# A change to a kernel

A Trainium2 kernel in Tile. Each change is traced through the code before it is run; then its result is given, and at the end why.

## The inputs

From the reference program:

~~~python
D_MODEL = 1024
BATCH = 1
SEQ = 256
DEPTH = 2
CHUNK = 64
Q_BLOCK = 128
N_MIXERS = 2
N_MLA_LAYERS = (DEPTH + 1) // 2
N_FOX_LAYERS = DEPTH // 2
D_FF = 256 * ((8 * D_MODEL // 3 + 255) // 256)
PLE_DIM = 256
MLA_HEADS = 8
MLA_NOPE = 128
MLA_ROPE = 64
MLA_V = 128
MLA_Q_LORA = 256
MLA_KV_LORA = 128
ROPE_THETA = 10000.0
FOX_HEADS = 8
FOX_HEAD_DIM = 128
NORM_EPS = 1e-6
NEG_INF = -1e30
kernel_name = "hybrid_mla_fox_macaron_trunk"
_drawn_inputs = setup_inputs
def setup_inputs(seed: int = 0) -> dict:
    key = jax.random.key(seed)
    ks = jax.random.split(key, 20)
    f32 = jnp.float32
    def dense(k, shape, fan_in):
        return jax.random.normal(k, shape, f32) * (fan_in ** -0.5)
    def gain(k, shape):
        return 1.0 + 0.05 * jax.random.normal(k, shape, f32)
    x = jax.random.normal(ks[0], (BATCH, SEQ, D_MODEL), f32)
    p = jax.random.normal(ks[1], (DEPTH, BATCH, SEQ, PLE_DIM), f32)
    offset = jax.random.randint(ks[2], (BATCH, 1), 0, 4096, dtype=jnp.int32)
    positions = (offset + jnp.arange(SEQ, dtype=jnp.int32)[None, :]).astype(jnp.int32)
    ffn_norm = gain(ks[3], (DEPTH, 2, D_MODEL))
    ffn_w_in = dense(ks[4], (DEPTH, 2, D_MODEL, 2 * D_FF), D_MODEL)
    ffn_w_out = dense(ks[5], (DEPTH, 2, D_FF, D_MODEL), D_FF)
    mix_norm = gain(ks[6], (DEPTH, D_MODEL))
    mla_w_down = dense(ks[7], (N_MLA_LAYERS, D_MODEL, MLA_Q_LORA + MLA_KV_LORA + MLA_ROPE), D_MODEL)
    mla_q_norm = gain(ks[8], (N_MLA_LAYERS, MLA_Q_LORA))
    mla_w_uq = dense(ks[9], (N_MLA_LAYERS, MLA_Q_LORA, MLA_HEADS * (MLA_NOPE + MLA_ROPE)), MLA_Q_LORA)
    mla_kv_norm = gain(ks[10], (N_MLA_LAYERS, MLA_KV_LORA))
    mla_w_ukv = dense(ks[11], (N_MLA_LAYERS, MLA_KV_LORA, MLA_HEADS * (MLA_NOPE + MLA_V)), MLA_KV_LORA)
    mla_w_o = dense(ks[12], (N_MLA_LAYERS, MLA_HEADS * MLA_V, D_MODEL), MLA_HEADS * MLA_V)
    fox_hd = FOX_HEADS * FOX_HEAD_DIM
    fox_w_in = dense(ks[13], (N_FOX_LAYERS, D_MODEL, 3 * fox_hd + FOX_HEADS), D_MODEL)
    fox_w_in = fox_w_in.at[..., 3 * fox_hd:].multiply(0.1)
    fox_b_f = jax.random.uniform(ks[14], (N_FOX_LAYERS, FOX_HEADS), f32, minval=1.0, maxval=6.0)
    fox_w_o = dense(ks[15], (N_FOX_LAYERS, fox_hd, D_MODEL), fox_hd)
    ple_norm = gain(ks[16], (DEPTH, D_MODEL))
    ple_w_gate = dense(ks[17], (DEPTH, D_MODEL, D_MODEL), D_MODEL)
    ple_w_proj = dense(ks[18], (DEPTH, PLE_DIM, D_MODEL), PLE_DIM)
    final_norm = gain(ks[19], (D_MODEL,))
    return {"x": x, "p": p, "positions": positions,
            "ffn_norm": ffn_norm, "ffn_w_in": ffn_w_in, "ffn_w_out": ffn_w_out,
            "mix_norm": mix_norm,
            "mla_w_down": mla_w_down, "mla_q_norm": mla_q_norm, "mla_w_uq": mla_w_uq,
            "mla_kv_norm": mla_kv_norm, "mla_w_ukv": mla_w_ukv, "mla_w_o": mla_w_o,
            "fox_w_in": fox_w_in, "fox_b_f": fox_b_f, "fox_w_o": fox_w_o,
            "ple_norm": ple_norm, "ple_w_gate": ple_w_gate, "ple_w_proj": ple_w_proj,
            "final_norm": final_norm}
def setup_inputs(seed=0):
    import zlib
    import numpy as np
    out = dict(_drawn_inputs(seed))
    spreads = {}
    factors = {'mla_q_norm': 8.0, 'mla_kv_norm': 4.619, 'ple_norm': 90.645}
    for name, (base, spread) in spreads.items():
        noise = np.random.default_rng([zlib.crc32(name.encode()), seed]).standard_normal(out[name].shape)
        drawn = base * np.exp(spread * noise) if base else spread * noise
        out[name] = __import__('jax').numpy.asarray(drawn.astype(out[name].dtype))
    for name, factor in factors.items():
        out[name] = (out[name] * factor).astype(out[name].dtype)
    return out
~~~

## The kernel

This version passes the check below. Parts that the changes do not touch are left out, as marked.

~~~python
import math
from fractions import Fraction
import numpy as np
import concourse.bass as bass
import concourse.tile as tile
from concourse import mybir
from concourse._compat import with_exitstack
from concourse.masks import make_identity
F32 = mybir.dt.float32
F32R = mybir.dt.float32r
BF16 = mybir.dt.bfloat16
I32 = mybir.dt.int32
AF = mybir.ActivationFunctionType
ALU = mybir.AluOpType
AX = mybir.AxisListType
P = 128
D = 1024
T = 256
KD = D // P
FF = 2816
KF = FF // P
H = 8
EPS = 1e-6
NEG = -1e30
G = 96
ROPE = 64
MLA_SCALE = 192.0 ** -0.5
FOX_SCALE = 128.0 ** -0.5
G_FFN = 0
G_MIX = 32
G_PLE = 48
G_FIN = 64
G_Q = 72
G_KV = 74
GAINS = 80
FV = (H + D) // 3
MLA_FILLS = {(6, 1): 3, (7, 1): 4, (8, 0): 1, (8, 1): 5, (9, 0): 4, (9, 1): 3, (10, 0): 2, (10, 1): 2}
MLA_HIGHS, MLA_LOWS = (0, 2, 6, 7, 8), (0, 1, 2, 6, 7, 8)
FOX_FILLS = {(8, 0): 4, (8, 1): 7, (9, 0): 6, (9, 1): 5}
PI_IN = 3.1415925
TURN = 2 * Fraction(314159265358979323846264338327950288419716939937510, 10 ** 50)
def _pieces(x, n, bits):
    out = []
    for _ in range(n - 1):
        q = Fraction(2) ** (math.floor(math.log2(x)) - bits + 1)
        out.append(float(x // q * q))
        x -= x // q * q
    return out + [float(np.float32(float(x)))]
class Weights:
    RAW, PAIRS = 4, 7
    def __init__(self, nc, pool, plan):
        self.nc, self.pool, self.plan = nc, pool, plan
        self.got = self.fetched = self.begun = self.loaded = 0
        self.live, self.raws, self.pairs = [], {}, {}
    def raw(self):
        src = self.plan[self.fetched]
        raw = self.pool.tile([P, src.shape[-1]], F32, name="raw", bufs=self.RAW)
        self.raws[self.fetched] = raw
        self.fetched += 1
        return raw, src
    def skip(self, n):
        self.fetched = self.ahead = n
    def fetch(self):
        while self.fetched < min(len(self.plan), max(self.ahead, self.loaded) + self.RAW):
            self.nc.sync.dma_start(*self.raw())
    def pair(self):
        n = self.plan[self.begun].shape[-1]
        self.pairs[self.begun] = [self.pool.tile([P, n], F32R, name=x, bufs=self.PAIRS) for x in ("whi", "wlo")]
        self.begun += 1
        return self.pairs[self.begun - 1]
    def high(self, i, c):
        self.nc.scalar.activation(self.pairs[i][0][:, c], self.raws[i][:, c], AF.Copy)
    def low(self, i, c):
        hi, lo = self.pairs[i]
        self.nc.vector.tensor_sub(lo[:, c], self.raws[i][:, c], hi[:, c].bitcast(F32))
    def begin(self):
        if self.begun < min(len(self.plan), min(self.live, default=self.got) + self.PAIRS):
            hi, _ = self.pair()
            self.high(self.begun - 1, slice(0, hi.shape[-1]))
            return True
    def pump(self, n=1, ahead=2):
        for _ in range(n):
            while self.begun < self.loaded + ahead and self.begin():
                pass
            if self.loaded == self.begun:
                return
            i = self.loaded
            self.low(i, slice(0, self.plan[i].shape[-1]))
            del self.raws[i]
            self.loaded += 1
            self.fetch()
    def catch_up(self, n=PAIRS - 3):
        if self.loaded < self.got + n:
            self.pump()
    def get(self, n=1):
        ids = list(range(self.got, self.got + n))
        self.got += n
        self.live += ids
        while self.loaded < self.got:
            self.pump()
        return [(i, *self.pairs.pop(i)) for i in ids]
    def done(self, *ws):
        for w in ws:
            self.live.remove(w[0])
@with_exitstack
def trunk(ctx, tc, xT, xt, pT, pos, freq, bf, lead0, lead1, ffn_in, ffn_out, w_down, w_uq, w_ukv, mla_o,
          fox_qk, fox_v, fox_o, ple_gate, ple_proj, ple_rows, gain_row, out):
    nc = tc.nc
    const = ctx.enter_context(tc.tile_pool(name="const", bufs=1))
    wp = ctx.enter_context(tc.tile_pool(name="wp", bufs=1))
    big = ctx.enter_context(tc.tile_pool(name="big", bufs=1))
    act = ctx.enter_context(tc.tile_pool(name="act", bufs=2))
    work = ctx.enter_context(tc.tile_pool(name="work", bufs=2))
    psum = ctx.enter_context(tc.tile_pool(name="psum", bufs=7, space=bass.MemoryType.PSUM))
    psm = ctx.enter_context(tc.tile_pool(name="psm", bufs=1, space=bass.MemoryType.PSUM))
    plan = []
    def plan_ffn(i):
        plan.extend(ffn_in[0, c] for c in range(0 if i else KD // 2))
        plan.extend(ffn_in[i, c] for c in range(0 if i else 4, 2 * KF))
        for d in range(KD):
            plan.extend(ffn_out[i, d, :, a * P:min(a + KD, KF) * P] for a in range(0, KF, KD))
    def plan_ple():
        plan.extend(ple_proj[0, c] for c in range(2))
        plan.extend(ple_gate[d] for d in range(KD))
    plan_ffn(0)
    plan.extend(w_down[c] for c in range(4))
    plan.extend((w_uq[0], w_ukv[0], w_uq[1], w_ukv[1]))
    plan.extend(w_uq[c] for c in range(2, H // 2))
    plan.extend(mla_o[d] for d in range(KD))
    plan_ffn(1)
    plan_ple()
    plan_ffn(2)
    plan.extend(fox_v[c, :, a * FV:min(a + 3, KD) * FV] for c in range(3) for a in range(0, KD, 3))
    plan.extend(fox_qk[c] for c in range(2 * H))
    plan.extend(fox_o[d] for d in range(KD))
    plan_ffn(3)
    plan.extend(ple_proj[1, c] for c in range(2))
    plan.extend(ple_rows[c, k] for c in range(2) for k in range(KD // 2))
    ROW = T + 4 * P
    lead = big.tile([P, 2 * KD + KD * ROW + 2 * D], F32, name="lead", tag="big")
    a, b = 2 * KD + T + 2 * P, 2 * KD + ROW
    nc.sync.dma_start(lead[:, :a], lead0[:, :a])
    nc.scalar.dma_start(lead[:, a:b], lead0[:, a:])
    state = const.tile([P, GAINS + KD * T], F32, name="state")
    g_sb, hT = state[:, :GAINS], state[:, GAINS:].rearrange("p (k t) -> p k t", k=KD)
    ready = const.tile([P, 2], F32, name="ready")
    nc.vector.memset(ready, 0.0)
    def table(f):
        nc.scalar.activation(ready[:, 1:], ready[:, :1], f)
    table(AF.Silu)
    ident = const.tile([P, P], F32, name="ident")
    make_identity(nc, ident)
    ones = const.tile([P, P], F32, name="ones")
    nc.gpsimd.memset(ones, 1.0)
    mhalf = const.tile([P, 2], F32, name="mhalf")
    nc.gpsimd.memset(mhalf, -0.5)
    def tmp(name):
        return work.tile([P, T], F32, name=name, tag="tmp", bufs=5)
    def bank(name, shape=(P, 2, T)):
        return psum.tile(list(shape), F32, name=name, tag="mm")
    W = Weights(nc, wp, plan)
    def split(hi, lo, src):
        nc.scalar.activation(hi, src, AF.Copy)
        rest(hi, lo, src)
    def rest(hi, lo, src):
        nc.vector.tensor_sub(lo, src, hi.bitcast(F32))
    def mm3(ps, w, x, first, last):
        nc.tensor.matmul(ps, w[0], x[0], start=first, stop=False)
        nc.tensor.matmul(ps, w[1], x[0], start=False, stop=False)
        nc.tensor.matmul(ps, w[0], x[1], start=False, stop=last)
    def part(ps, w, x, ks, last=None, at=None):
        last = ks[-1] if last is None else last
        at = at or (lambda k: k * P)
        for k in ks:
            a = at(k)
            hi, lo = (t[:, a:a + P] for t in w[1:])
            if len(ps.shape) == 2:
                mm3(ps, (hi, lo), (x[:, k, 0, :], x[:, k, 1, :]), k == 0, k == last)
            else:
                nc.tensor.matmul(ps, hi, x[:, k], start=k == 0, stop=False)
                nc.tensor.matmul(ps[:, 1, :], lo, x[:, k, 0, :], start=False, stop=k == last)
    def parts(ps):
        return [ps] if len(ps.shape) == 2 else [ps[:, 0, :], ps[:, 1, :]]
    def block(ps, x, within=None, at=5):
        w, = W.get()
        if within:
            part(ps, w, x, range(at), KD - 1)
            within()
            part(ps, w, x, range(at, KD))
        else:
            part(ps, w, x, range(KD))
        W.done(w)
    def blocks(ps, x):
        ws = W.get(len(ps))
        for ks in (range(KD - 2), range(KD - 2, KD - 1), range(KD - 1, KD)):
            for p, w in zip(ps, ws):
                part(p, w, x, ks, KD - 1)
        W.done(*ws)
    class Norm:
        def __init__(self, gain, blocks, dim, tag="u", table=g_sb):
            self.g = table[:, gain:gain + blocks]
            self.dim, self.acc, self.sums = dim, None, None
            self.pair = act.tile([P, blocks, 2, T], F32R, name=tag, bufs=2 if tag == "u" else 1)
        def high(self, b, src, vector=False, cuts=(slice(0, T),)):
            g = self.g[:, b:b + 1]
            for c in cuts:
                if vector:
                    nc.vector.tensor_scalar(self.pair[:, b, 0, c], src[:, c], g, None, op0=ALU.mult)
                else:
                    nc.scalar.activation(self.pair[:, b, 0, c], src[:, c], AF.Copy, scale=g)
        def low(self, b, src, cuts=(slice(0, T),)):
            g = self.g[:, b:b + 1]
            for c in cuts:
                nc.vector.scalar_tensor_tensor(self.pair[:, b, 1, c], src[:, c], g,
                                               self.pair[:, b, 0, c].bitcast(F32), op0=ALU.mult, op1=ALU.subtract)
        def square(self, src, cuts=(slice(0, T),)):
            sq = work.tile([P, T], F32, name="sq", bufs=3)
            for c in cuts:
                nc.scalar.activation(sq[:, c], src[:, c], AF.Square)
            if self.acc is None:
                self.acc = sq
            else:
                new = work.tile([P, T], F32, name="acc", bufs=2)
                nc.gpsimd.tensor_add(new, self.acc, sq)
                self.acc = new
        def last(self, b, src):
            self.high(b, src, True)
            self.low(b, src)
            self.square(src)
        def by_token(self):
            pst = self.sums
            if pst is None:
                pst = psm.tile([P, 2], F32, name="pst", tag="small")
                for t in range(2):
                    nc.tensor.matmul(pst[:, t:t + 1], self.acc[:, t * P:(t + 1) * P], ones[:, :1], start=True,
                                     stop=True)
            v = work.tile([P, 2], F32, name="v")
            nc.vector.tensor_scalar(v, pst, 1.0 / self.dim, EPS, op0=ALU.mult, op1=ALU.add)
            self.rtok = work.tile([P, 2], F32, name="rtok", bufs=3)
            nc.gpsimd.tensor_tensor(self.rtok, v, mhalf, op=ALU.pow)
        def by_column(self):
            pb = psm.tile([P, T], F32, name="pb", tag="small")
            for t in range(2):
                nc.tensor.matmul(pb[:, t * P:(t + 1) * P], self.rtok[:, t:t + 1].to_broadcast([P, P]), ident,
                                 start=True, stop=True)
            self.rb = work.tile([P, T], F32, name="rb", bufs=3)
            nc.scalar.activation(self.rb, pb, AF.Copy)
            self.rb2 = self.rb.rearrange("p (o t) -> p o t", o=1).to_broadcast([P, 2, T])
    def ffn(norm, nxt, then=None, first=None, meanwhile=None, later=None):
        hs = big.tile([P, KF, 2, T], F32R, name="hs", tag="big")
        meanwhile = meanwhile or iter(())
        gu, hid = {}, {}
        def evacuate(c, i, ps):
            two = work.tile([P, 2, T], F32, name="two", tag="pair2", bufs=4)
            nc.vector.tensor_mul(two, ps, norm.rb2)
            gu[c, i] = tmp("gu")
            nc.gpsimd.tensor_add(gu[c, i], two[:, 0, :], two[:, 1, :])
        def hidden(c):
            h = hid.pop(c)
            split(hs[:, c, 0, :], hs[:, c, 1, :], h)
        def gate(c, ps, pumps=1):
            evacuate(c, 0, ps)
            W.pump(pumps)
            if c:
                hidden(c - 1)
            sg = tmp("sg")
            nc.scalar.activation(sg, gu.pop((c, 0)), AF.Silu)
            gu[c, 0] = sg
        def up(c, ps, pumps=1):
            evacuate(c, 1, ps)
            hid[c] = tmp("hid")
            nc.gpsimd.tensor_mul(hid[c], gu.pop((c, 0)), gu.pop((c, 1)))
            W.pump(pumps)
            if c % 2:
                W.catch_up()
            if first and c == 8:
                nc.sync.dma_start(state, xT)
        waits = [(bank("pg"), bank("pu"))]
        if first:
            waits.append((bank("pg"), bank("pu")))
            first([p for ps in waits for p in ps])
        else:
            blocks(waits[0], norm.pair)
            W.pump(2)
        at = len(waits)
        for c in range(at, KF):
            pg = bank("pg")
            block(pg, norm.pair)
            if c == at:
                if not first:
                    norm.by_token()
                W.pump()
            else:
                gate(c, pg)
            pu = bank("pu")
            block(pu, norm.pair)
            if c == at:
                norm.by_column()
# ... lines 299 to 303 left out
        for d in range(KD):
            ps = bank("po")
            for a in range(0, KF, KD):
# ... lines 307 to 309 left out
                if a + KD < KF:
                    W.pump()
                    if d == a == 0:
                        hidden(KF - 1)
                    for _ in range(2):
                        next(meanwhile, None)
            for i in range(2):
                nc.vector.scalar_tensor_tensor(hT[:, d, :], ps[:, i, :], 0.5, hT[:, d, :], op0=ALU.mult, op1=ALU.add)
            if d < KD - 1:
                nxt.high(d, hT[:, d, :])
# ... lines 320 to 334 left out
    def attention(project, score, v, mask, scale, nxt, lag, fills, early, cumq=None):
        late = lag > 2
        os = act.tile([P, H, 2, T], F32R, name="os", tag="u")
# ... lines 338 to 340 left out
        def scores(h):
            ps = bank("psc", (P, 3 * P))
            score(h, (ps[:, :P], ps[:, P:]))
            m = work.tile([P, 2], F32, name="m", bufs=3)
            pr = work.tile([P, 3 * P], F32, name="pr", bufs=4)
# ... lines 346 to 348 left out
            nm = work.tile([P, 2], F32, name="nm", bufs=3)
# ... lines 350 to 352 left out
            else:
                by = scale, scale
                top = work.tile([P, 2], F32, name="top", bufs=3)
                nc.vector.scalar_tensor_tensor(top, m, scale, cumq[:, h, :], op0=ALU.mult, op1=ALU.add)
                nc.vector.tensor_sub(nm, cumq[:, h, :], top)
            den = work.tile([P, 2], F32, name="den", bufs=3)
# ... lines 359 to 361 left out
        def shares(h):
            pr, den = probs[h]
            inv = work.tile([P, 2], F32, name="inv", bufs=3)
            nc.vector.reciprocal(inv, den)
            nc.vector.tensor_scalar(pr[:, :P], pr[:, :P], inv[:, 0:1], None, op0=ALU.mult)
            nc.vector.tensor_scalar(pr[:, P:], pr[:, P:], inv[:, 1:2], None, op0=ALU.mult)
        def turn(h):
            pr, _ = probs.pop(h)
            pt = bank("pt", (P, 3 * P))
            for i in range(3):
                nc.tensor.transpose(pt[:, i * P:(i + 1) * P], pr[:, i * P:(i + 1) * P], ident)
            turned[h] = work.tile([P, 3 * P], F32, name="ptS", bufs=3)
            nc.scalar.activation(turned[h], pt, AF.Copy)
        def values(h):
            p = turned.pop(h)
            po = bank("po", (P, T))
            nc.tensor.matmul(po, v[:, 0, h * P:(h + 1) * P], p[:, :T], start=True, stop=False)
            nc.tensor.matmul(po[:, P:], v[:, 1, h * P:(h + 1) * P], p[:, T:], start=False, stop=True)
            nc.scalar.activation(os[:, h, 0, :], po, AF.Copy)
            lows.append((os[:, h, 0, :], os[:, h, 1, :], po))
        def low():
            while lows:
                rest(*lows.pop())
        ws, pss, upto = {}, {}, {}
        ready = 0
        def fill(d, n):
            if d not in ws:
                ws[d], = W.get()
                pss[d] = bank("ps2", (P, 2, T) if d < KD - 3 else (P, T))
            if upto.setdefault(d, 0) < n:
                part(pss[d], ws[d], os, range(upto[d], n), H - 1)
                upto[d] = n
# ... lines 394 to 423 left out
        for h in range(H + lag):
# ... lines 425 to 444 left out
            elif h in MLA_LOWS:
                W.pump(ahead=0)
            ready = h - lag - late
            fill_some(fills.get((h, 1), 0))
# ... lines 449 to 461 left out
    def keys_values():
        kqv = big.tile([P, 2 * KF, T], F32, name="kqv", tag="big")
        return kqv[:, :24, :], kqv[:, 24:32, :].rearrange("p (t c) n -> p t (c n)", t=2), kqv[:, 32:34, :]
    def mla(norm, nxt):
        pq = bank("pq0", (P, T)), bank("pq1", (P, T))
        pkv, pr = bank("pkv", (P, T)), bank("pr", (P, T))
        blocks(pq, norm.pair)
        norm.by_token()
        table(AF.Exp)
        W.pump()
        block(pkv, norm.pair, norm.by_column, 6)
        nq = Norm(G_Q, 2, 2 * P, tag="q")
        nkv = Norm(G_KV, 1, P, tag="kv")
# ... lines 475 to 486 left out
        cr = work.tile([P, T], F32, name="cr", bufs=1, tag="c2")
        nc.vector.tensor_mul(cr, ck, norm.rb)
        W.pump()
        block(pr, norm.pair)
        turned = tmp("turned")
        nc.vector.tensor_mul(turned, pr, cr)
# ... lines 493 to 496 left out
        def queries(hp, half):
            if half == 0:
                held[:] = W.get()
                ps = bank("ps")
                for s in range(2):
                    part(ps[:, s, :], held[0], nq.pair, range(2), at=lambda k: k * 3 * P + s * P)
                nc.scalar.activation(qT[:, 2 * hp:2 * hp + 2, :], ps, AF.Copy)
                return
            ps = bank("ps", (P, T))
            part(ps, held[0], nq.pair, range(2), at=lambda k: k * 3 * P + 2 * P)
            W.done(held[0])
            yz = work.tile([P, 2, T], F32, name="yz", tag="pair2", bufs=4)
            nc.vector.tensor_mul(yz, ps.rearrange("p (o t) -> p o t", o=1).to_broadcast([P, 2, T]), cs)
            for s, (own, other) in enumerate((halves, halves[::-1])):
                nc.sync.dma_start(qr[own, 2 * hp + s, :], yz[own, 0, :])
                nc.sync.dma_start(qr[other, 2 * hp + s, :], yz[own, 1, :])
        queries(0, 0)
        W.pump()
        nkv.by_token()
        queries(0, 1)
        W.pump()
        w, = W.get()
        pk = []
        for hp in range(H // 2):
            ps = bank("ps")
            for s in range(2):
                part(ps[:, s, :], w, nkv.pair, range(1), at=lambda k: (2 * hp + s) * P)
            pk.append(ps)
            if hp == 1:
# ... lines 526 to 529 left out
        ps = bank("pk", (P, T))
        nc.tensor.matmul(ps, once, turned, start=True, stop=True)
        nc.scalar.activation(kr[:, 0, :], ps, AF.Copy)
        for own, other in (halves, halves[::-1]):
            nc.sync.dma_start(kr[other, 1, :], kr[own, 0, :])
        nq.by_token()
        for i in range(2, 4):
            nc.vector.tensor_mul(kT[:, 2 * i:2 * i + 2, :], pk[i], nkv.rb2)
        queries(1, 0)
        W.pump()
        queries(1, 1)
        qscale = work.tile([P, 2], F32, name="qscale", bufs=1)
        nc.vector.tensor_scalar(qscale, nq.rtok, MLA_SCALE, None, op0=ALU.mult)
        w, = W.get()
        def values(t, c, vector=False):
            ps = bank("psv", (P, 512))
            mm3(ps, [nkv.pair[:, 0, a, t * P:(t + 1) * P] for a in range(2)],
                [a[:, c * 512:(c + 1) * 512] for a in w[1:]], True, True)
            to, r = v[:, t, c * 512:(c + 1) * 512], nkv.rtok[:, t:t + 1]
            if vector:
                nc.vector.tensor_scalar(to, ps, r, None, op0=ALU.mult)
            else:
                nc.scalar.activation(to, ps, AF.Copy, scale=r)
        values(0, 0)
        W.pump()
        values(1, 0)
        def project(h, half):
            if h < H - 4 and half == h % 2:
                queries(h // 2 + 2, half)
            elif (h, half) == (4, 1):
                values(0, 1, True)
            elif (h, half) == (5, 1):
                values(1, 1, True)
                W.done(w)
        def score(h, dst):
            for t in range(2):
                nc.tensor.matmul(dst[t], qT[:, h, t * P:(t + 1) * P], kT[:, h, :(t + 1) * P], start=t == 0, stop=False)
            for t in range(2):
                nc.tensor.matmul(dst[t], qr[:, h, t * P:(t + 1) * P], kr[:, h % 2, :(t + 1) * P], start=False,
                                 stop=t == 1)
        attention(project, score, v, cmask[:, 0, :], qscale, nxt, 3, MLA_FILLS, 4)
    def fox(norm, nxt):
        kq, v, _ = keys_values()
        cum = work.tile([G, T], F32, name="cum", bufs=1)
        drop = work.tile([G, T], BF16, name="drop", bufs=1)
        cumq = work.tile([P, H, 2], F32, name="cumq", bufs=1)
        zt = work.tile([P, 2, G], F32, name="zt", bufs=1)
        gate = act.tile([G, 4, T], F32, name="gate", tag="q", bufs=1)
# ... lines 578 to 580 left out
        def gates():
            pz = psm.tile([G, T], F32, name="pz", tag="small")
            for t in range(2):
                nc.tensor.transpose(pz[:, t * P:(t + 1) * P], zt[:, t, :], ident)
            z, e, u, n = (gate[:, i, :] for i in range(4))
            nc.vector.tensor_scalar(z, pz, bf_sb, None, op0=ALU.add)
            nc.scalar.activation(e, z, AF.Abs)
            nc.scalar.activation(e, e, AF.Exp, scale=-1.0)
            yield
            nc.vector.tensor_scalar(u, e, 1.0, None, op0=ALU.add)
            nc.vector.scalar_tensor_tensor(e, u, 1.0, e, op0=ALU.subtract, op1=ALU.subtract)
            nc.scalar.activation(u, u, AF.Ln)
# ... lines 593 to 596 left out
            yield
            nc.vector.tensor_tensor_scan(cum, ones[:G, :1].to_broadcast([G, T]), z, 0.0, op0=ALU.mult, op1=ALU.add)
            nc.vector.tensor_scalar(n, cum, -1.0 / FOX_SCALE, None, op0=ALU.mult)
            yield
            for i in range(3):
                part = work.tile([G, T], BF16, name="part", bufs=1)
# ... lines 603 to 608 left out
        def gates_by_token():
            pc = psm.tile([P, 2, H], F32, name="pc", tag="small")
            for t in range(2):
                nc.tensor.transpose(pc[:, t, :], cum[:H, t * P:(t + 1) * P], ident[:H, :H])
            nc.vector.tensor_copy(cumq, pc.rearrange("p t h -> p h t"))
        for c in range(3):
            pv = [bank("pv0", (P, FV)), bank("pv1", (P, FV))]
            for k in range(KD):
# ... lines 617 to 619 left out
                for t in range(2):
                    mm3(pv[t], [norm.pair[:, k, u, t * P:(t + 1) * P] for u in range(2)],
                        [u[:, a:a + FV] for u in w[1:]], k == 0, k == KD - 1)
                if (c, k) == (0, 5):
# ... lines 624 to 630 left out
                if k % 3 == 2 or k == KD - 1:
                    W.done(w)
                    W.pump()
                    if k == 2:
                        W.catch_up(5)
            b = 0 if c else H
            for t in range(2):
                r = norm.rtok[:, t:t + 1]
# ... lines 639 to 643 left out
        def project(h, half):
            if (h, half) == (0, 1):
                gates_by_token()
            ps = bank("ps")
            block(ps, norm.pair)
            two = work.tile([P, 2, T], F32, name="two", tag="pair2", bufs=4)
            nc.vector.tensor_mul(two, ps, norm.rb2)
            (nc.vector if half else nc.gpsimd).tensor_add(kq[:, 2 * h + half, :], two[:, 0, :], two[:, 1, :])
            if (h, half) != (H - 1, 1):
                W.pump()
        def score(h, dst):
            for t in range(2):
                nc.tensor.matmul(dst[t], kq[:, 2 * h, t * P:(t + 1) * P], kq[:, 2 * h + 1, :(t + 1) * P],
                                 start=t == 0, stop=False)
            for t in range(2):
                nc.tensor.matmul(dst[t], pick[:, h:h + 1].to_broadcast([G, P]), drop[:, :(t + 1) * P],
                                 start=False, stop=t == 1)
        attention(project, score, v, cmask[:, 1, :], FOX_SCALE, nxt, 2, FOX_FILLS, 4, cumq=cumq)
    class Embedding:
        def __init__(self, i):
            self.i = i
        def rows(self, d):
            if d == 0:
                both = act.tile([P, 2, 2, D], F32, name="rows", tag="u")
                self.squares = both[:, 0].rearrange("p c (t k n) -> p c t k n", t=2, k=KD // 2)
                self.h = both[:, 1].rearrange("p c (t n) -> p c t n", t=2)
            c, k = divmod(d, KD // 2)
            nc.vector.transpose(self.squares[:, c, :, k, :], hT[:, d, :].rearrange("p (t n) -> p t n", t=2))
            if k == KD // 2 - 1:
                src = self.squares[:, c].rearrange("p t k (s b) -> p (t k) s b", b=32)
                to = self.h[:, c].rearrange("p t (k q b) -> p (t k) q b", q=4, b=32)
                for q in range(4):
                    for s in range(4):
                        nc.sync.dma_start(to[s * 32:(s + 1) * 32, :, q, :], src[q * 32:(q + 1) * 32, :, s, :])
        def __call__(self, d):
            if self.i:
                self.rows(d)
            if d == 1:
                self.raw = work.tile([P, 2, T], F32, name="p_sb", tag="pair2", bufs=4)
                nc.scalar.dma_start(self.raw, pT[self.i])
            elif d == 4:
                self.pair = act.tile([P, 2, 2, T], F32R, name="q", bufs=1)
                split(self.pair[:, :, 0, :], self.pair[:, :, 1, :], self.raw)
    def ple(pp, norm, nxt):
        def gated(d, z, e):
            zg, sg, ge = tmp("zg"), tmp("sg"), tmp("ge")
            src = hT[:, d, :]
            nc.vector.tensor_mul(zg, z, norm.rb)
            nc.scalar.activation(sg, zg, AF.Sigmoid)
            if d:
                if d < KD - 2:
                    nxt.square(hT[:, d - 1, :])
                nxt.low(d - 1, hT[:, d - 1, :])
            if d < 2:
                W.pump(2 - d)
            elif d < KD - 1:
                W.catch_up(3)
            nc.vector.tensor_mul(ge, e, sg)
            nc.vector.tensor_add(src, src, ge)
            if d < KD - 1:
                nxt.high(d, src)
            else:
                nxt.high(d, src, True)
                nxt.low(d, src)
                for b in (d, d - 2, d - 1):
                    nxt.square(hT[:, b, :])
                W.pump()
        es = big.tile([P, KD, T], F32, name="es", tag="big")
        for c in range(2):
            w, = W.get()
            for i in range(4):
                if i % 2 == 0:
                    pe = bank("pe")
                if (c, i) == (1, 3):
                    norm.by_column()
                part(pe[:, i % 2, :], w, pp, range(2), at=lambda k: k * 512 + i * P)
                if i % 2:
                    nc.scalar.activation(es[:, 4 * c + i - 1:4 * c + i + 1, :], pe, AF.Copy)
            W.done(w)
            if c == 0:
                norm.by_token()
            W.pump(2 - c)
        for d in range(KD):
            ps = bank("ps", (P, T))
            block(ps, norm.pair)
            gated(d, ps, es[:, d, :])
    def ple_by_token(pp, h, norm):
        fin = big.tile([P, 5, D], F32, name="fin", tag="big")
        es, done, gain = fin[:, :2, :], fin[:, 2:4, :], fin[:, 4, :]
        nc.sync.dma_start(gain, gain_row.to_broadcast([P, D]))
        N = D // 2
        half = [slice(0, N), slice(N, D)]
        sums = work.tile([P, 2, 3], F32, name="sums", bufs=1)
        def rows(ps, w, x, k, a, t, last):
            mm3(ps, [x[:, k, i, t * P:(t + 1) * P] for i in range(2)], [i[:, a] for i in w[1:]], k == 0, k == last)
        def gated(t, ps, a, i):
            sg = work.tile([P, N], F32, name="sgr", tag="pair2", bufs=4)[:, :a.stop - a.start]
            nc.scalar.activation(sg, ps, AF.Sigmoid, scale=norm.rtok[:, t:t + 1])
            nc.vector.tensor_mul(sg, es[:, t, a], sg)
            src = stream(t, a)
            nc.vector.tensor_add(src, src, sg)
            nc.scalar.activation(sg, src, AF.Square, accum_out=sums[:, t, i:i + 1])
        def stream(t, a):
            c = a.start // N
            return h[:, c, t, a.start - c * N:a.stop - c * N]
        def weigh(t, a):
            nc.vector.tensor_mul(es[:, t, a], stream(t, a), gain[:, a])
        def mean(t, i):
            v = work.tile([P, 1], F32, name="v1", bufs=4)
            nc.vector.tensor_scalar(v, sums[:, t, i:i + 1], 1.0 / D, means[t], op0=ALU.mult, op1=ALU.add)
            means[t] = v
        def store(t, cuts):
            for i, (eng, a) in enumerate(cuts):
                if eng is nc.scalar:
                    nc.scalar.activation(done[:, t, a], es[:, t, a], AF.Copy, scale=rs[t])
                else:
                    nc.vector.tensor_scalar(done[:, t, a], es[:, t, a], rs[t], None, op0=ALU.mult)
                (nc.scalar if t and eng is nc.scalar else nc.sync).dma_start(out[t * P:(t + 1) * P, a], done[:, t, a])
        def root(t):
            rs[t] = work.tile([P, 1], F32, name="r")
            nc.gpsimd.tensor_tensor(rs[t], means[t], mhalf[:, :1], op=ALU.pow)
        means, rs = {0: EPS, 1: EPS}, {}
        for c in range(2):
            w, = W.get()
            for t in range(2):
                pe = bank("pe", (P, N))
                for j in range(2):
                    rows(pe, w, pp, j, half[j], t, 1)
                nc.scalar.activation(es[:, t, half[c]], pe, AF.Copy)
            W.done(w)
            if c == 0:
                norm.by_token()
            W.pump()
        W.pump()
        ps = [bank("ps", (P, N)) for _ in range(2)]
        for k in range(0, KD, 2):
            w, = W.get()
            for t in range(2):
                for j in range(2):
                    rows(ps[t], w, norm.pair, k + j, half[j], t, KD - 1)
            W.done(w)
            W.pump()
        ws = W.get(KD // 2)
        for t in range(2):
            gated(t, ps[t], half[0], 0)
            weigh(t, half[0])
            mean(t, 0)
        cuts = [(0, N, D), (1, N, N + T), (1, N + T, D)]
        lasts = []
        for i, (t, a, b) in enumerate(cuts):
            lasts.append(bank("ps", (P, b - a)))
            for k in range(KD):
                o = (k % 2 - 1) * N
                rows(lasts[i], ws[k // 2], norm.pair, k, slice(a + o, b + o), t, KD - 1)
        cuts = [slice(a, b) for t, a, b in cuts]
        gated(0, lasts[0], cuts[0], 1)
        weigh(0, cuts[0])
        mean(0, 1)
        root(0)
        gated(1, lasts[1], cuts[1], 1)
        store(0, [(nc.vector, a) for a in half])
        weigh(1, cuts[1])
        mean(1, 1)
        gated(1, lasts[2], cuts[2], 2)
        weigh(1, cuts[2])
        mean(1, 2)
        root(1)
        c = N - P
        store(1, [(nc.scalar, slice(0, c)), (nc.vector, slice(c, D))])
        W.done(*ws)
    tokens = lead[:, 2 * KD + KD * ROW:].rearrange("p (t d) -> p t d", t=2)
    steps = lead[:, 2 * KD:2 * KD + KD * ROW].rearrange("p (k n) -> p k n", k=KD)
    W.skip(KD // 2)
    for k in range(1, KD):
        nc.sync.dma_start(steps[:, k, :], lead1[k - 1])
    for t in range(2):
        nc.sync.dma_start(*W.raw())
    for t in range(2):
        nc.sync.dma_start(tokens[:, t, :], xt[t])
    W.fetch()
    n0 = Norm(G_FFN, KD, D, table=lead)
    warm = const.tile([P, T], BF16, name="warm")
    nc.vector.memset(warm, 0.0)
    cold = bank("cold", (P, T))
    for _ in range(16):
        nc.tensor.matmul(cold, warm[:, :P], warm, start=True, stop=True)
    for k in range(KD):
        if k % 2 == 0:
            hi, lo = W.pair()
        c = slice(k % 2 * 4 * P, (k % 2 + 1) * 4 * P)
        n0.high(k, steps[:, k, :T], vector=k == 0)
        n = 4 * P if k else 2 * P
        for a in range(0, 4 * P, n):
            nc.scalar.activation(hi[:, c][:, a:a + n], steps[:, k, T + a:T + a + n], AF.Copy)
        n0.low(k, steps[:, k, :T])
        rest(hi[:, c], lo[:, c], steps[:, k, T:])
        if k % 2:
            W.loaded += 1
    def first(ps):
        w, = W.get()
        for x, y, z in ((1, 0, 0), (1, 1, 1), (2, 0, 1)):
            for i, p in enumerate(ps):
                nc.tensor.matmul(p[:, z, :], w[x][:, i * P:(i + 1) * P], n0.pair[:, 0, y, :], start=z == 0,
                                 stop=False)
        for k in range(1, KD):
            if k % 2 == 0:
                w, = W.get()
            for i, p in enumerate(ps):
                part(p, w, n0.pair, range(k, k + 1), KD - 1, at=lambda x: (k % 2 * 4 + i) * P)
            if k % 2:
                W.done(w)
                W.pump()
            if k == 1:
                n0.sums = const.tile([P, 2], F32, name="sums")
                for t in range(2):
                    nc.scalar.activation(tokens[:, t, :], tokens[:, t, :], AF.Square,
                                         accum_out=n0.sums[:, t:t + 1])
            if k == 4:
                n0.by_token()
    cmask = const.tile([P, 2, 2 * P], BF16, name="cmask")
    bf_sb = const.tile([G, 1], F32, name="bf_sb")
    pick = const.tile([G, H], BF16, name="pick")
    fr = const.tile([P, 1], F32, name="fr")
    cs = const.tile([P, 2, T], F32, name="cs")
    ck = const.tile([P, T], F32, name="ck")
    once = const.tile([P, P], F32, name="once")
    def tables():
        nc.gpsimd.memset(bf_sb, 0.0)
        for a in range(0, G, 32):
            nc.sync.dma_start(bf_sb[a:a + H, :], bf)
        nc.sync.dma_start(fr, freq)
        pos_i = work.tile([P, T], I32, name="pos_i", bufs=1, tag="c2")
        nc.sync.dma_start(pos_i, pos.to_broadcast([P, T]))
        yield
        nc.gpsimd.memset(cmask, 0.0)
# ... lines 879 to 881 left out
        both = work.tile([G, H], F32, name="both", bufs=1)
# ... lines 883 to 886 left out
        r = work.tile([P, T], F32, name="ang", bufs=1, tag="kr")
        nc.vector.tensor_copy(r, pos_i)
        yield
        nc.vector.tensor_scalar(r, r, fr, None, op0=ALU.mult)
        yield
        st = act.tile([P, 4, T], F32, name="st", tag="q", bufs=1)
        s, t, n, q = (st[:, i, :] for i in range(4))
        def turns(q, unit):
            magic = 1.5 * 2.0 ** 23
            nc.vector.tensor_scalar(n, q, 1.0 / float(unit), magic, op0=ALU.mult, op1=ALU.add)
            yield
            nc.vector.tensor_scalar(n, n, magic, None, op0=ALU.subtract)
            yield
        def less(x, n, c):
            nc.vector.scalar_tensor_tensor(x, n, -c, x, op0=ALU.mult, op1=ALU.add)
        units = [TURN * 2 ** i for i in (21, 11, 0)]
        p = _pieces(units[0], 5, 12)
# ... lines 904 to 907 left out
        yield
        nc.vector.tensor_scalar(s, n, -p[2], None, op0=ALU.mult)
        yield
        nc.vector.tensor_scalar(t, n, -p[3], None, op0=ALU.mult)
        yield
        less(t, n, p[4])
# ... lines 914 to 933 left out
        for op, c in ((ALU.is_gt, math.pi), (ALU.is_lt, -math.pi)):
            nc.vector.tensor_scalar(q, r, c, -2.0 * c, op0=op, op1=ALU.mult)
            yield
            nc.vector.tensor_add(r, r, q)
            yield
        nc.vector.tensor_scalar(r, r, PI_IN, -PI_IN, op0=ALU.min, op1=ALU.max)
        yield
        nc.vector.scalar_tensor_tensor(q, r, -1.0, r, op0=ALU.mult, op1=ALU.max)
        yield
        nc.vector.tensor_scalar(q, q, -1.0, 0.5 * math.pi, op0=ALU.mult, op1=ALU.add)
        yield
        nc.scalar.activation(cs[:, 0, :], q, AF.Sin)
        nc.scalar.activation(cs[:, 1, :], r, AF.Sin)
        yield
        for a in (0, 64):
            nc.vector.tensor_scalar(cs[a:a + 32, 1, :], cs[a:a + 32, 1, :], -1.0, None, op0=ALU.mult)
            yield
        half = slice(0, ROPE), slice(ROPE, P)
        for i, a in enumerate(half):
            nc.vector.tensor_copy(ck[a, :], cs[a, i, :])
            yield
            nc.vector.tensor_copy(once[a, :ROPE], ident[a, a])
            yield
        for a, b in ((64, 32), (96, 0)):
            nc.vector.tensor_scalar(once[:, a:a + 32], once[:, b:b + 32], -1.0, None, op0=ALU.mult)
            yield
    n1 = Norm(G_MIX, KD, D)
    ffn(n0, n1, None, first, tables())
    for i in range(2):
        n2 = Norm(G_FFN + 8 * (2 * i + 1), KD, D)
        if i == 0:
            mla(n1, n2)
        else:
            fox(n1, n2)
        n3 = Norm(G_PLE + 8 * i, KD, D)
        p = Embedding(i)
        ffn(n2, n3, AF.Sigmoid, later=p)
        if i == 0:
            n0, n1 = Norm(G_FFN + 16, KD, D), Norm(G_MIX + 8, KD, D)
            ple(p.pair, n3, n0)
            ffn(n0, n1, AF.Exp)
        else:
            ple_by_token(p.pair, p.h, n3)
def _cols(w, n):
    k, m = w.shape
    return np.ascontiguousarray(w.reshape(k // P, P, m // n, n).transpose(2, 1, 0, 3)).reshape(m // n, P, -1)
def _layout(x, p, positions, ffn_norm, ffn_w_in, ffn_w_out, mix_norm, mla_w_down, mla_q_norm, mla_w_uq,
            mla_kv_norm, mla_w_ukv, mla_w_o, fox_w_in, fox_b_f, fox_w_o, ple_norm, ple_w_gate,
            ple_w_proj, final_norm):
    a = {}
    xT = x[0].T.reshape(KD, P, T).transpose(1, 0, 2).reshape(P, KD * T)
    a["xt"] = np.ascontiguousarray(x[0].reshape(2, P, D))
    a["pT"] = np.ascontiguousarray(p[:, 0].transpose(0, 2, 1).reshape(2, 2, P, T).transpose(0, 2, 1, 3))
    a["pos"] = np.ascontiguousarray(positions.reshape(1, T))
    g = np.concatenate([ffn_norm.reshape(-1), mix_norm.reshape(-1), ple_norm.reshape(-1), final_norm.reshape(-1),
                        mla_q_norm.reshape(-1), mla_kv_norm.reshape(-1)])
    g = np.concatenate([g.reshape(75, P).T, np.zeros((P, GAINS - 75), g.dtype)], axis=1)
    a["xT"] = np.ascontiguousarray(np.concatenate([g, xT], axis=1))
    inv = (10000.0 ** (-np.arange(0, ROPE, 2, dtype=np.float64) / ROPE)).astype(np.float32)
    a["freq"] = np.ascontiguousarray(np.tile(inv, 4).reshape(P, 1))
    a["bf"] = np.ascontiguousarray(fox_b_f.reshape(H, 1))
    w = ffn_w_in.reshape(4, KD, P, 2, KF, P)
    lead = w[0, :, :, :, :2].transpose(0, 1, 3, 2, 4).reshape(KD, P, 4 * P)
    lead = np.concatenate([xT.reshape(P, KD, T).transpose(1, 0, 2), lead], axis=2)
# ... lines 998 to 1024 left out
_ORDER = ["xT", "xt", "pT", "pos", "freq", "bf", "lead0", "lead1", "ffn_in", "ffn_out", "w_down", "w_uq", "w_ukv", "mla_o",
          "fox_qk", "fox_v", "fox_o", "ple_gate", "ple_proj",
          "ple_rows", "gain_row"]
def kernel(**inputs):
# ... lines 1029 to 1033 left out
    for name in _ORDER:
        v = np.ascontiguousarray(laid[name])
        arrays[f"in_{name}_dram"] = v
        args.append(nc.dram_tensor(f"in_{name}_dram", v.shape, mybir.dt.from_np(v.dtype), kind="ExternalInput").ap())
    o = nc.dram_tensor("out_0_dram", (T, D), F32, kind="ExternalOutput").ap()
# ... lines 1039 to 1044 left out
~~~

## The check

Each version is built for the chip and then run in the instruction-level simulator with its race detector on. The run must end, and the outputs must be finite and agree with the reference within bounds. A version can fail by a data race, a semaphore race, a deadlock, NaN or inf, wrong values, a read of memory that it has not written, or a refusal by the build. The simulator fills memory that was never written with NaN and refuses most reads of bytes that still belong to an earlier tile. Tile gives a tile its slot at its first write; tiles of one tag take their slots in the order in which the code first writes them, while other ready work may be reordered; a deadlock over slots is found when the kernel is built.

## Change 1, to the kernel above

~~~diff
--- before.py
+++ after.py
@@ -669,12 +669,14 @@
                 self.h = both[:, 1].rearrange("p c (t n) -> p c t n", t=2)
             c, k = divmod(d, KD // 2)
             nc.vector.transpose(self.squares[:, c, :, k, :], hT[:, d, :].rearrange("p (t n) -> p t n", t=2))
-            if k == KD // 2 - 1:
-                src = self.squares[:, c].rearrange("p t k (s b) -> p (t k) s b", b=32)
-                to = self.h[:, c].rearrange("p t (k q b) -> p (t k) q b", q=4, b=32)
-                for q in range(4):
-                    for s in range(4):
-                        nc.sync.dma_start(to[s * 32:(s + 1) * 32, :, q, :], src[q * 32:(q + 1) * 32, :, s, :])
+            if d == KD // 2 - 1:
+                self.place(0)
+        def place(self, c):
+            src = self.squares[:, c].rearrange("p t k (s b) -> p (t k) s b", b=32)
+            to = self.h[:, c].rearrange("p t (k q b) -> p (t k) q b", q=4, b=32)
+            for q in range(4):
+                for s in range(4):
+                    nc.sync.dma_start(to[s * 32:(s + 1) * 32, :, q, :], src[q * 32:(q + 1) * 32, :, s, :])
         def __call__(self, d):
             if self.i:
                 self.rows(d)
@@ -727,31 +729,30 @@
             ps = bank("ps", (P, T))
             block(ps, norm.pair)
             gated(d, ps, es[:, d, :])
-    def ple_by_token(pp, h, norm):
+    def ple_by_token(p, norm):
+        pp, h = p.pair, p.h
         fin = big.tile([P, 5, D], F32, name="fin", tag="big")
         es, done, gain = fin[:, :2, :], fin[:, 2:4, :], fin[:, 4, :]
         nc.sync.dma_start(gain, gain_row.to_broadcast([P, D]))
         N = D // 2
         half = [slice(0, N), slice(N, D)]
-        sums = work.tile([P, 2, 3], F32, name="sums", bufs=1)
         def rows(ps, w, x, k, a, t, last):
             mm3(ps, [x[:, k, i, t * P:(t + 1) * P] for i in range(2)], [i[:, a] for i in w[1:]], k == 0, k == last)
-        def gated(t, ps, a, i):
+        def gated(t, ps, a):
             sg = work.tile([P, N], F32, name="sgr", tag="pair2", bufs=4)[:, :a.stop - a.start]
             nc.scalar.activation(sg, ps, AF.Sigmoid, scale=norm.rtok[:, t:t + 1])
             nc.vector.tensor_mul(sg, es[:, t, a], sg)
             src = stream(t, a)
             nc.vector.tensor_add(src, src, sg)
-            nc.scalar.activation(sg, src, AF.Square, accum_out=sums[:, t, i:i + 1])
+            v = work.tile([P, 1], F32, name="v1", bufs=4)
+            nc.vector.tensor_tensor_reduce(sg, src, src, 1.0 / D, means[t], op0=ALU.mult, op1=ALU.add,
+                                           accum_out=v)
+            means[t] = v
         def stream(t, a):
             c = a.start // N
             return h[:, c, t, a.start - c * N:a.stop - c * N]
         def weigh(t, a):
             nc.vector.tensor_mul(es[:, t, a], stream(t, a), gain[:, a])
-        def mean(t, i):
-            v = work.tile([P, 1], F32, name="v1", bufs=4)
-            nc.vector.tensor_scalar(v, sums[:, t, i:i + 1], 1.0 / D, means[t], op0=ALU.mult, op1=ALU.add)
-            means[t] = v
         def store(t, cuts):
             for i, (eng, a) in enumerate(cuts):
                 if eng is nc.scalar:
@@ -774,6 +775,7 @@
             if c == 0:
                 norm.by_token()
             W.pump()
+        p.place(1)
         W.pump()
         ps = [bank("ps", (P, N)) for _ in range(2)]
         for k in range(0, KD, 2):
@@ -785,9 +787,8 @@
             W.pump()
         ws = W.get(KD // 2)
         for t in range(2):
-            gated(t, ps[t], half[0], 0)
+            gated(t, ps[t], half[0])
             weigh(t, half[0])
-            mean(t, 0)
         cuts = [(0, N, D), (1, N, N + T), (1, N + T, D)]
         lasts = []
         for i, (t, a, b) in enumerate(cuts):
@@ -796,17 +797,14 @@
                 o = (k % 2 - 1) * N
                 rows(lasts[i], ws[k // 2], norm.pair, k, slice(a + o, b + o), t, KD - 1)
         cuts = [slice(a, b) for t, a, b in cuts]
-        gated(0, lasts[0], cuts[0], 1)
+        gated(0, lasts[0], cuts[0])
         weigh(0, cuts[0])
-        mean(0, 1)
         root(0)
-        gated(1, lasts[1], cuts[1], 1)
+        gated(1, lasts[1], cuts[1])
         store(0, [(nc.vector, a) for a in half])
         weigh(1, cuts[1])
-        mean(1, 1)
-        gated(1, lasts[2], cuts[2], 2)
+        gated(1, lasts[2], cuts[2])
         weigh(1, cuts[2])
-        mean(1, 2)
         root(1)
         c = N - P
         store(1, [(nc.scalar, slice(0, c)), (nc.vector, slice(c, D))])
@@ -973,7 +971,7 @@
             ple(p.pair, n3, n0)
             ffn(n0, n1, AF.Exp)
         else:
-            ple_by_token(p.pair, p.h, n3)
+            ple_by_token(p, n3)
 def _cols(w, n):
     k, m = w.shape
     return np.ascontiguousarray(w.reshape(k // P, P, m // n, n).transpose(2, 1, 0, 3)).reshape(m // n, P, -1)
~~~

### Trace

1. Contents of the diff, hunk by hunk.
   - `Embedding.rows`: the 16 copies from `squares` to `h` move into `place(c)`. `rows` now calls it only for `d == 3`, with `c = 0`. Buffer: the `both` tile, tag "u".
   - `ple_by_token(p, norm)`: takes the object and reads `p.pair` and `p.h`. The `sums` tile goes.
   - `gated`: loses argument `i`. The ScalarE Square with `accum_out` and the `mean` step become one VectorE `tensor_tensor_reduce` that writes `sg` and a new `v1` tile [P, 1], with `means[t]` as its last positional operand.
   - `mean` is removed, with its calls.
   - `p.place(1)` is added after the two-trip `c` loop and before `W.pump()`.
   - Call sites of `gated` and `ple_by_token` are adapted.

2. Names. `p` at the bottom is `Embedding(i)`. For `i = 1`, `__call__` runs `rows`, which sets `self.squares` and `self.h` at `d == 0`; `self.pair` is set at `d == 4`. In `ple_by_token` no loop or assignment rebinds `p` before `p.place(1)`; `ps`, `pe` and `pp` are different names. For `i = 0`, `rows` is not called, so `place` is never reached and `ple(p.pair, ...)` is as before. Every new name is bound before use.

3. Loops of the copies. Trips `d = 0..2` give `c, k = 0, 0..2` and transposes only. `d = 3` transposes into `squares[:, 0, :, 3, :]` and then runs `place(0)`: 16 copies, q and s from 0 to 3. `d = 4..7` transpose into `squares[:, 1, :, 0..3, :]` with no copy. Then `place(1)` reads `squares[:, 1]` and writes `h[:, 1]`. The views match the old ones with `c = 1`. Each copy moves 32 partitions, and the 16 (q, s) pairs cover all four partition groups and all four column groups.

4. Is `h[:, 1]` written before its first read? `stream(t, a)` takes `c = a.start // 512`. The first two `gated` calls use `half[0]`, so `c = 0`. Cuts (0, 512, 1024), (1, 512, 768) and (1, 768, 1024) give `c = 1`. `place(1)` stands in code before all three, so Tile records the copy as producer and the `tensor_add` waits for it. The call `later(7)` is in left-out lines of `ffn`; the earlier version needed that same trip to fill `h[:, 1]`, and the `ffn` call precedes `ple_by_token`.

5. Could the `both` slot be taken by another tile between `place(0)` and `place(1)`? Tag "u" has two slots. After `both`, the printed code of `ple_by_token` makes no "u" tile: its tiles come from `big`, `work`, `psum` and `psm`, with `wp` behind `W`. `n3`, the other live "u" tile, was created earlier. Nothing claims the slot, and the later accesses extend the tile's release anyway.

6. Could moving 16 copies on the sync queue make a cycle? Ahead of `place(1)` now stands the `gain` copy, which waits for the `big` slot held by `hs`. `hs` is freed by the preceding ffn's matmuls, which do not need `h`. Weight copies ahead of it wait for raw slots, freed by `low` on VectorE and `high` on ScalarE. `place(1)` itself waits for transposes of `d = 4..7`, older VectorE work that needs only `hT` and `both`. The copies behind `place(1)` therefore see delay only.

7. The `v1` tag, bufs=4. First writes in order: t0 first half (slot 0), t1 first half (1), t0 second (2), t1 second (3), t1 third (slot 0 again). The fifth needs the first `v1` released; its one reader is the third reduce, earlier on VectorE. The fifth reads slot 3 while writing slot 0. The old code also made five tiles. `root(0)` reads slot 2 and `root(1)` reads the fifth tile, through cross-engine dependencies that Tile makes.

8. The "pair2" scratch, bufs=4. Five `sgr` tiles follow older users. The fifth's first write, the Sigmoid on ScalarE, waits for the first `sg`, whose last access is now the VectorE reduce. That reduce needs data from the first Sigmoid only. No later ScalarE instruction stands in front of it, so the wait ends.

9. Is the reduce legal as an instruction? `src` is F32 in SBUF, [P, 512] or [P, 256], given as both inputs; both start at partition 0, as do `sg`, `v` and the pointer scalar `means[t]`. The two-inputs-in-different-quadrants hazard therefore does not arise. Everything is F32, so accumulation is not at reduced precision. The Trainium skill's VectorE text allows [P, 1] scalars per partition and describes an op that also writes its accumulator as two instructions. The exact argument list of `tensor_tensor_reduce`, and whether its start value may be a tile, the Trainium skill does not say. That stays open, without a printed line against it.

10. Arithmetic, read as scaled products added to a start value. With `op0=mult`, `1.0 / D`, `op1=add` and start `means[t]`: t0 first gives EPS + sum(src²)/1024 over 512 columns, and its second adds the other 512. For t1 the widths are 512, 256, 256, total 1024. EPS enters once per t, through `means = {0: EPS, 1: EPS}`. The old `mean` produced the same: `sums/D + means[t]`. `root` then applies the -0.5 power.

11. Order around the overwritten scratch. `sg` is read by `tensor_add(src, src, sg)` and then overwritten by the reduce; `src` is written by that add and read by the reduce. The VectorE rule that its drain alone does not make a same-engine read-after-write safe applies here, and Tile tracks these pairs as tile accesses and emits the waits. The chained `v` of t1's second part and its read by the third reduce are covered alike. `weigh` writes `es[:, t, a]` after `tensor_mul(sg, es, sg)`, also tracked.

12. Waits that went with removed code: the ScalarE read of `src` and write of `sums`, and the VectorE read of `sums`. Nothing else reads `sums`. Both `means` entries are still replaced before `root`, and `store` still takes `rs[t]` made by `root(t)` ahead of it in code.

13. Weighing. Copies, slots, queue order and arithmetic all close. The riskiest new access is the read of `h[:, 1]` after the moved copies, closed by `p.place(1)` standing ahead of every `gated` call. What remains is the acceptance of a tile as the start value by the reduce instruction, where a refusal by the build is the first conceivable failure and a different meaning of the scalar the second. The forecast is a pass.

Verdict before the run: it passes the check (chance of passing: 73 in 100).

### Result

The version passed the check. It also gave the right result on a Trainium2 chip.

## Why change 1 passed

A near version read memory that it had not written, or went out of bounds:

~~~text
RuntimeError: Attempt to read data for sbuf tensor rows_9867 (id: 1807) accessed memory that's potentially conflicting with
  - u_7270 (line 204, id: 1328)
~~~

From that version to this one:

~~~diff
--- before.py
+++ after.py
@@ -77,5 +77,4 @@
         if self.begun < min(len(self.plan), min(self.live, default=self.got) + self.PAIRS):
             hi, _ = self.pair()
-            print('hi',self.begun-1) if self.begun>330 else 0
             self.high(self.begun - 1, slice(0, hi.shape[-1]))
             return True
@@ -776,6 +775,7 @@
             if c == 0:
                 norm.by_token()
-            W.pump(); print('A', c, W.fetched, len(W.plan), W.loaded)
-        W.pump(); print('B', W.fetched, len(W.plan))
+            W.pump()
+        p.place(1)
+        W.pump()
         ps = [bank("ps", (P, N)) for _ in range(2)]
         for k in range(0, KD, 2):
@@ -785,5 +785,5 @@
                     rows(ps[t], w, norm.pair, k + j, half[j], t, KD - 1)
             W.done(w)
-            W.pump();print('C', k, W.fetched)
+            W.pump()
         ws = W.get(KD // 2)
         for t in range(2):
~~~

The riskiest point is the second half of `h`. In the passing kernel, `rows` ran the 16 copies whenever `k == KD // 2 - 1`, so both `d == 3` and `d == 7` filled `h`. Now `rows` fills only column half 0, through `self.place(0)`. Half 1 is filled by the single line `p.place(1)`, ahead of the three `gated` calls on `cuts`, for which `a.start // N` is 1 and `stream` reads `h[:, 1]`.

The near version differs in behaviour from this one only by lacking `p.place(1)`; its other differing lines are prints. There `h[:, 1]` was allocated inside `both` but never written. `rows` shares tag `"u"` with the `Norm` pairs, so those bytes still belonged to `u_7270`, which the message names beside `rows_9867`. The message does not name the instruction; the first reader of `h[:, 1]` in code order is the `tensor_add(src, src, sg)` in `gated`.

The deciding rule comes from the check's statement and the message: a slot's bytes stay the earlier tile's until the new tile writes them. Since `place(1)` precedes those reads in code, Tile's tracking orders them after its copies. The new reduction keeps the sum of `src * src / D` added to `means[t]`, and the build accepted a tile as its start value.

The trace in hindsight. The forecast was right. Step 4 decided it: three later cuts take `c = 1`, and `p.place(1)` stands before them, the very line the near version lacked. Recounted, the 16 copies per half, the five `v1` tiles over four slots and the widths 512, 256, 256 agree with the code.

Step 8 is false in "That reduce needs data from the first Sigmoid only": the reduce reads `src`, which also rests on `es` and on the `h[:, 0]` copies; its `means[t]` is still the constant `EPS`. Its conclusion stands, as those are earlier producers.

The result settles step 9's open doubt about a tile as the reduction's start value, in the build and on the chip. Step 4 rested partly on the left-out `later` call in `ffn`.

To carry over. When copies that fill a tile in parts are moved out of a loop, match each part that is read later to a copy that still runs before that read; a part left unfilled in a reused slot still holds the earlier tile's bytes.
